# A change to a kernel

A Trainium2 kernel in raw Bass. Each change is traced through the code before it is run; then its result is given, and at the end why.

## The inputs

From the reference program:

~~~python
D_MODEL = 1024
BATCH = 1
SEQ = 512
DEPTH = 2
N_HEADS = 16
N_KV_HEADS = 2
HEAD_DIM = 64
GROUP = N_HEADS // N_KV_HEADS
ROT_DIM = HEAD_DIM // 4
ROPE_THETA = 500000.0
WINDOW = 128
BLOCK = 128
CONV_CH = D_MODEL // 2
CONV_WIDTH = 31
D_FF = -(-(8 * D_MODEL) // (3 * 256)) * 256
EPS = 1e-6
Q_W = N_HEADS * HEAD_DIM
KV_W = N_KV_HEADS * HEAD_DIM
IN_W = Q_W + 2 * KV_W + 2 * CONV_CH + 2 * D_MODEL
SPLITS = tuple(int(s) for s in np.cumsum([Q_W, KV_W, KV_W, CONV_CH, CONV_CH, D_MODEL])[:])
DEPTH_2 = 1
EXPAND = 2
D_MIX = EXPAND * D_MODEL
D_SSD = D_MIX // 2
D_SB = D_MIX - D_SSD
N_SSD_HEADS = D_SSD // HEAD_DIM
N_SB_HEADS = D_SB // HEAD_DIM
SSD_GROUPS = 2
SSD_STATE = 128
CONV_WIDTH_2 = 4
D_CONV = D_SSD + 2 * SSD_GROUPS * SSD_STATE
SSD_CHUNK = 128
SB_BLOCK = 128
D_FF_2 = -(-8 * D_MODEL // (3 * 256)) * 256
N_MOD = 6
IN_SPLITS = [int(s) for s in np.cumsum([D_SSD, D_CONV, N_SSD_HEADS, D_SB, D_SB])]
D_IN_PROJ = IN_SPLITS[-1] + D_SB
def setup_inputs(seed=0):
    out = dict(first_inputs(seed))
    for name, value in second_inputs(seed + 1).items():
        if name != "x":
            out[name + "_2"] = value
    return out
def setup_inputs(seed=0):
    import zlib
    import numpy as np
    out = dict(_drawn_inputs(seed))
    spreads = {}
    factors = {'norm_mix': 4.391,
     'q_norm': 8.0,
     'k_norm': 8.0,
     'sinks': 8.0,
     'conv_b': 2.93,
     'conv_ln_g': 5.027,
     'conv_ln_b': 5.571,
     'norm_ffn': 2.827,
     'b_ada_2': 5.878,
     'norm1_w_2': 8.0,
     'conv_b_2': 64.0,
     'd_skip_2': 200.0,
     'ssd_norm_w_2': 173.07,
     'q_norm_w_2': 80.627,
     'k_norm_w_2': 86.918,
     'norm2_w_2': 22.727}
    for name, (base, spread) in spreads.items():
        noise = np.random.default_rng([zlib.crc32(name.encode()), seed]).standard_normal(out[name].shape)
        drawn = base * np.exp(spread * noise) if base else spread * noise
        out[name] = __import__('jax').numpy.asarray(drawn.astype(out[name].dtype))
    for name, factor in factors.items():
        out[name] = (out[name] * factor).astype(out[name].dtype)
    return out
~~~

## The kernel

This version passes the check below. Parts that the changes do not touch are left out, as marked.

~~~python
import concourse.bass as bass
from concourse import mybir
from contextlib import ExitStack
F32, F32R, BF16, I32 = mybir.dt.float32, mybir.dt.float32r, mybir.dt.bfloat16, mybir.dt.int32
ACT, ALU = mybir.ActivationFunctionType, mybir.AluOpType
AX = mybir.AxisListType
P, T, D = 128, 512, 1024
KT = D // P
BLK = T // P
DEPTH = 2
HD, NH = 64, 16
FT = 22
CT, TAPS = 4, 31
EPS = 1e-6
NEG = -1.0e30
RW, RR = 4, 2
C_U, C_K, C_Q, C_V, C_GATE, C_CO, C_WO, C_GU, C_DN = 0, 8, 9, 17, 18, 34, 38, 46, 90
# ... lines 18 to 27 left out
LAYER_PARAMS, LAYER_COLS = columns([("norm_mix", KT), ("norm_ffn", KT), ("qk_gain", 9), ("sink", NH),
                                    ("conv_w", CT * TAPS), ("conv_b", CT), ("ln_g", CT), ("ln_b", CT)])
# ... lines 30 to 34 left out
CONSTS, N_CONSTS = columns([("ident", P), ("ones", P), ("halves", 64), ("later", P), ("keep", P), ("swap", P),
                            ("cos", T), ("sin", T)])
def build(nc, x_t, stream, ada, params, consts, masks, out_t):
    ctx = ExitStack()
    with ctx:
# ... lines 40 to 47 left out
        hh, hl = sb("hh", [P, KT, T], F32R), sb("hl", [P, KT, T], F32R)
# ... lines 49 to 64 left out
        with ExitStack() as region:
            q = sb("q", [P, KT, T], F32, region)
            th = sb("th", [P, 2, KT, T], F32, region)
            prob = sb("prob", [P, 2, 4, 2 * P], F32, region)
            prob_t = sb("prob_t", [P, 2, 4, P], F32, region)
            k = sb("k", [P, T], F32, region)
            v_t, v = sb("v_t", [P, T], F32, region), sb("v", [P, BLK, P], F32, region)
            glu = sb("glu", [P, CT, T + TAPS - 1], F32, region)
            conv = sb("conv", [P, CT, T], F32, region)
            q_floor, k_root, k_rstd = (sb(n, [P, w], F32, region) for n, w in (("q_floor", BLK), ("k_root", 2 * BLK), ("k_rstd", 2 * BLK)))
            q_root, q_scale, q_minus = (sb(n, [P, BLK * NH], F32, region) for n in ("q_root", "q_scale", "q_minus"))
        with ExitStack() as region:
# ... lines 77 to 79 left out
            ch = sb("ch", [P, CT, T], F32R, region)
            sb("pad_glu", [P, CT * (TAPS - 1)], F32, region)
            cl = sb("cl", [P, CT, T], F32R, region)
# ... lines 83 to 106 left out
        bank = ctx.enter_context(nc.psum_tensor("bank", [P, 8, T], F32))
# ... lines 108 to 133 left out
        turned, turned_out, pv_ready, pv_out = (stage(n) for n in ("turned", "turned_out", "pv_ready", "pv_out"))
        gate_free, gate_tanh = stage("gate_free"), stage("gate_tanh")
        conv_ready, mean_ready, centred, conv_normed = (stage(n) for n in ("conv_ready", "mean_ready", "centred", "conv_normed"))
# ... lines 137 to 155 left out
        tap_ready, tap_added = stage("tap_ready"), stage("tap_added")
        mean_out, var_out, gated = stage("mean_out"), stage("var_out"), stage("gated")
        co_ready, co_out = stage("co_ready"), stage("co_out")
        conv_summed, ln_summed = stage("conv_summed"), stage("ln_summed")
        square_sums = stage("square_sums")
        sum_ready = stage("sum_ready")
        down_ready = stage("down_ready")
        suffix_ready = stage("suffix_ready")
        v2_copied = stage("v2_copied")
        ssd_added = stage("ssd_added")
        def par_l(l, name, j=0, n=1):
            at = l * LAYER_COLS + LAYER_PARAMS[name][0] + j
            return par[:, at:at + n]
        def par_m(name, j=0, n=1, rows=P):
            at = DEPTH * LAYER_COLS + MIX_PARAMS[name][0] + j
            return par[0:rows, at:at + n]
        def cst_of(name):
            at, n = CONSTS[name]
            return cst[:, at:at + n]
        ident, ones, swap, halves = cst_of("ident"), cst_of("ones"), cst_of("swap"), cst_of("halves")
        cos, sin = cst_of("cos"), cst_of("sin")
        minus_later, keep = cst_of("later"), cst_of("keep")
        minus_ones, head_blocks = keep, swap
        SQ_MIX, SQ_QK, SQ_LN, SQ_FFN, SQ_LAYER = 0, 8, 17, 21, 29
# ... lines 180 to 187 stand in the diff
        M_DT, M_XBC, M_Z, M_SQ, M_OUT = 0, 1, 13, 21, 37
        S_NORM1, S_SSD, S_HEADS, S_NORM2 = 0, 8, 16, 32
# ... lines 190 to 202 stand in the diff
        def ssd_blocks(t):
            return range(SSD_EARLY, 22) if t == 0 else range(SSD_STEP * t + 16, SSD_STEP * t + 22)
        def ssd_tile_after(t, i):
            n = ssd_blocks(t)[i] + 1
            return n // KT - 1 if n % KT == 0 else None
        v_tmp = [root, rstd]
        within = [[tmp[:, 2, :], tmp[:, 3, :]], [cos, sin]]
        across = [tmp[:, 4, :], tmp[:, 5, :]]
        SQUARES_AFTER = {0: [], 1: [], 2: [0], 3: [1, 2]}
        EARLY_ROOT = {i: [i - 2] for i in range(4, 14)}
        LATE_ROOT = {2: [0], 3: [1], 13: [12], 14: [13], 15: [14]}
        NORMS_AT = {0: [], 1: [], 13: [11, 12]} | {i: [i - 2] for i in range(2, 13)}
        SSD_BANK = {1: 7}
        MG2 = MB + M_OUT
        END_AT = 2 * BLK * NH
        acc_of = lambda i: bank[:, 4 + i % 3, :]
        norm1_squares = [tmp[:, i, :] for i in range(6)] + [root[:, :], rstd[:, :]]
        def group(g):
            return g % 4, g // 4
        block = ctx.enter_context(nc.Block())
        @block.sync
        def _(sp):
            sp.dma_start(par[:, :], params).then_inc(params_in, 16)
            sp.dma_start(raw[:, 0, :], stream[0]).then_inc(raw_in[0], 16)
# ... lines 227 to 244 left out
        def _(pool):
# ... lines 246 to 268 left out
            for l in range(DEPTH):
# ... lines 270 to 272 left out
                for i in range(C_U + 2, C_GATE + 16):
                    c = c0 + i
                    rest(c + RW, (c + RW) % RW, (c + RW) % RR)
                    adds = ADDS_AT.get(i, 0)
# ... lines 277 to 279 left out
                done = c0 + C_GATE + 16 + RW
            rests(done, N_CHUNKS)
        @block.scalar
        def _(act):
# ... lines 284 to 294 left out
            def round_slot(c, slot, raw_slot, landed, wait_used=True):
# ... lines 296 to 298 left out
                af(wh[:, slot, :], raw[:, raw_slot, :], ACT.Copy).then_inc(hi_ready, 1)
# ... lines 300 to 315 left out
            for l in range(DEPTH):
                c0, m0, s0 = l * C_LAYER, l * M_LAYER, l * SQ_LAYER
                for t in range(KT):
# ... lines 319 to 323 left out
                    af(hh[:, t, :], x[:, t, :], ACT.Copy, scale=par_l(l, "norm_mix", t)).then_inc(hh_ready, 1)
# ... lines 325 to 328 left out
                def products(i):
                    for p in range(multiplied[0], multiplied[0] + PRODUCTS_AT[i]):
                        t, j = PRODUCTS[p]
                        act.wait_ge(glu_ready, CT * l + t + 1)
                        w = par_l(l, "conv_w", t * TAPS + j)
                        if j == 0:
                            af(conv[:, t, :], glu[:, t, 0:T], ACT.Identity, bias=par_l(l, "conv_b", t), scale=w).then_inc(tap_ready, 1)
                        else:
                            k = p - 1 - t
                            if k >= 4:
                                act.wait_ge(tap_added, N_ADDS * l + k - 3)
                            af(th[:, 0, 4 + k % 4, :], glu[:, t, j:j + T], ACT.Copy, scale=w).then_inc(tap_ready, 1)
                    multiplied[0] += PRODUCTS_AT[i]
                for t in range(CT):
# ... lines 343 to 346 left out
                    if t >= 1:
                        products(2 * t)
                        products(2 * t + 1)
                act.wait_ge(used, c0 + C_K + 1)
                round_chunk(c0 + C_K + RW)
                act.wait_ge(lin_free, m0 + M_K + 1)
                square(s0 + SQ_QK, k[:, :])
                products(C_K)
                for t in range(KT):
                    act.wait_ge(used, c0 + C_Q + t + 1)
                    round_chunk(c0 + C_Q + t + RW)
# ... lines 358 to 361 left out
                    products(C_Q + t)
                round_chunk(c0 + C_V + RW)
# ... lines 364 to 367 left out
                products(C_V)
                def gate(g):
                    act.wait_ge(gate_free, 16 * l + g + 1)
                    if g == 12:
                        act.wait_ge(tap_added, N_ADDS * (l + 1))
                    af(th[:, 1 - g // 8, g % 8, :], tmp[:, 2 + g % 2, :], ACT.Tanh, scale=0.5).then_inc(gate_tanh, 1)
                    round_chunk(c0 + C_GATE + g + RW)
                for g in range(EARLY_GATES):
                    gate(g)
                    products(C_GATE + g)
                def exps(g):
                    n, j = group(g)
                    lo = P if n == 0 else 0
                    b = 2 * (g % 2)
                    act.wait_ge(max_ready, 2 * (16 * l + g) + 1)
                    if g >= 2:
                        act.wait_ge(turned, 16 * l + g - 1)
                    for i in range(4):
                        kv, at = i // 2, n * NH + 2 * (2 * j + i % 2) + i // 2
                        af(prob[:, g % 2, i, lo:], bank[:, b + kv, (i % 2) * 2 * P + lo:(i % 2 + 1) * 2 * P], ACT.Exp,
                           bias=neg_max[:, g % 2, i:i + 1], scale=q_scale[:, at:at + 1], accum_out=den[:, g % 2, i:i + 1])
                    act.wait_ge(max_ready, 2 * (16 * l + g) + 2)
                    af(sink_exp[:, g % 2, :], sink_arg[:, g % 2, :], ACT.Exp).then_inc(exp_ready, 1)
                def merged_hi(m):
                    act.wait_ge(merged, KT * l + m + 1)
                    af(mh[:, m, :], tmp[:, 4 + m % 2, :], ACT.Copy, scale=0.5).then_inc(mh_ready, 1)
# ... lines 394 to 399 stand in the diff
                    act.wait_ge(turned, 16 * l + g + 1)
                    if g >= 1:
# ... lines 402 to 408 stand in the diff
                        for t in range(CT):
                            act.wait_ge(centred, CT * l + (t + 1 if t < 3 else CT))
                            af(tmp[:, LN_TMP[t], :], conv[:, t, :], ACT.Square).then_inc(sq_ready, 1)
                    if g == 9 - LN_EARLY:
                        act.wait_ge(var_out, l + 1)
                        af(root[:, :], tmp[:, 5, :], ACT.Sqrt).then_inc(root_ready, 1)
                    if g == 11 - LN_EARLY:
                        for t in range(CT):
                            act.wait_ge(conv_normed, CT * l + t + 1)
                            af(conv[:, t, :], conv[:, t, :], ACT.Silu, bias=par_l(l, "ln_b", t), scale=par_l(l, "ln_g", t)).then_inc(silu_ready, 1)
                    if g == 12 - LN_EARLY:
                        for t in range(CT):
                            act.wait_ge(silu_ready, CT * l + t + 1)
                            af(ch[:, t, :], conv[:, t, :], ACT.Copy).then_inc(ch_ready, 1)
                    if g >= CO_FROM:
                        merged_hi(2 * (g - CO_FROM))
# ... lines 425 to 431 stand in the diff
                for m in range(2 * (16 - CO_FROM), KT):
                    merged_hi(m)
                    if m % 2 == 0:
                        after_out(m // 2)
                for t in range(KT):
                    act.wait_ge(used, c0 + C_WO + t + 1)
                    round_chunk(c0 + C_WO + t + RW)
                    act.wait_ge(x_new, 16 * l + t + 1)
                    square(s0 + SQ_FFN + t, x[:, t, :])
                    af(hh[:, t, :], x[:, t, :], ACT.Copy, scale=par_l(l, "norm_ffn", t)).then_inc(hh_ready, 1)
                root_of_sum(2 * l + 2)
                cg, mg, pg = c0 + C_GU, l * M_LAYER + M_GU, l * FT
                with act.Fori(0, FT // 2) as i:
                    for p in range(2):
                        s = (cg + 2 * p) % RW
                        act.wait_ge(lin_free, i * 4 + (mg + 2 * p + 1))
                        af(tmp[:, 2 + p, :], tmp[:, 2 + p, :], ACT.Silu).then_inc(ffn_silu, 1)
                        round_slot(i * 4 + (cg + 2 * p + RW), s, s % RR, i * 32 + 16 * ((cg + 2 * p + RW) // RR + 1))
                        act.wait_ge(ffn_act, i * 2 + (pg + p + 1))
                        af(ah[:, bass.ts(i * 2 + p, T)], tmp[:, 4 + p, :], ACT.Copy).then_inc(ah_ready, 1)
                        s = (cg + 2 * p + 1) % RW
                        round_slot(i * 4 + (cg + 2 * p + 1 + RW), s, s % RR, i * 32 + 16 * ((cg + 2 * p + 1 + RW) // RR + 1))
                def load_ada(a):
                    if a >= 2:
# ... lines 456 to 464 left out
            def rounded_tiles(nu, shift):
                n = nu - N1
                for t in range(KT):
                    act.wait_ge(xn_ready, 8 * n + t + 1)
                    bias = {} if shift is None else {"bias": mod[:, shift + t:shift + t + 1]}
                    af(hh[:, t, :], tmp[:, 2 + t % 4, :], ACT.Copy if shift is None else ACT.Identity, **bias).then_inc(hh_ready, 1)
# ... lines 471 to 498 left out
            for t in range(KT):
# ... lines 500 to 504 left out
                if t == 0:
                    for g in range(2):
                        act.wait_ge(bn_turned, g + 1)
                        af(bn[:, g, :, :].rearrange("p a b -> p (a b)"), bank[:, 4 + g, :], ACT.Copy).then_inc(bn_out, 1)
            def copy_v(t):
# ... lines 510 to 512 left out
                af(v_tmp[t % 2][:, :], bank[:, 6, :], ACT.Copy).then_inc(v2_copied, 1)
                round_chunk(CB + B_V + t + RW)
            def put_v(t):
                act.wait_ge(v2_turned, t + 1)
                af(v2[:, :, t * P:t * P + P], bank[:, 7, :].rearrange("p (a b) -> p a b", a=BLK), ACT.Copy).then_inc(v2_out, 1)
# ... lines 518 to 539 left out
            for t in range(KT):
                act.wait_ge(y_normed, t + 1)
                af(sh_[:, t, :], z[:, t, :], ACT.Copy).then_inc(ssdh_ready, 1)
# ... lines 543 to 559 left out
            def heads_out(t):
                act.wait_ge(o_ready, t + 1)
                af(hh[:, t, :], bank[:, 7, :], ACT.Copy).then_inc(oh_ready, 1)
# ... lines 563 to 587 left out
            for t in range(KT):
                act.wait_ge(x_new, XN + t + 1)
                square(SB + S_NORM2 + t, x[:, t, :])
                af(x_gained[:, t, :], x[:, t, :], ACT.Copy, scale=mod_gain[:, 1, t:t + 1]).then_inc(gained, 1)
# ... lines 592 to 595 left out
            with act.Fori(0, FT // 2) as i:
                for p in range(2):
# ... lines 598 to 603 left out
                    af(ah[:, bass.ts(i * 2 + p, T)], tmp[:, 4 + p, :], ACT.Copy).then_inc(ah_ready, 1)
# ... lines 605 to 607 left out
        def _(dve):
# ... lines 609 to 635 left out
            for l in range(DEPTH):
                c0, m0 = l * C_LAYER, l * M_LAYER
                def gained_rest(nu, t, gain):
                    dve.wait_ge(hh_ready, 8 * nu + t + 1)
                    stt(hl[:, t, :], x[:, t, :], gain, hh[:, t, :].bitcast(F32), ALU.mult, ALU.subtract).then_inc(hl_ready, 1)
# ... lines 641 to 647 left out
                if l == 0:
# ... lines 649 to 653 left out
                    nc.vector.tensor_copy(ident_bf[:, :], ident).then_inc(consts_ready, 1)
                    dve.wait_ge(consts_ready, 1)
                link(ts(neg_sink[:, :], par_l(l, "sink", 0, NH), -1.0, None, ALU.mult))
                ts(par_l(l, "conv_w", 0, CT * TAPS), par_l(l, "conv_w", 0, CT * TAPS), 0.5, None, ALU.mult)
# ... lines 658 to 661 left out
                own = [(0, j) for j in range(SPLIT, TAPS)] + [(t, j) for t in (2, 3) for j in range(TAPS)]
                tapped = [0]
                def taps(n):
                    for t, j in own[tapped[0]:tapped[0] + n]:
                        w, acc = par_l(l, "conv_w", t * TAPS + j), bank[:, max(5, 4 + t), :]
                        if j == (0 if t else SPLIT):
                            link(ts(acc, glu[:, t, j:j + T], w, None, ALU.mult))
                        else:
                            link(stt(acc, glu[:, t, j:j + T], w, acc, ALU.mult, ALU.add))
                        if j == TAPS - 1 and t:
                            ts(conv[:, t, :], acc, par_l(l, "conv_b", t), None, ALU.add).then_inc(conv_ready, 1)
                    tapped[0] += n
                def join_split():
                    dve.wait_ge(tap_added, N_ADDS * l + SPLIT - 1)
                    tt(conv[:, 0, :], conv[:, 0, :], bank[:, 5, :], ALU.add).then_inc(conv_ready, 1)
                for t in range(CT):
                    ma = M_U + 2 * t
                    dve.wait_ge(used, c0 + C_U + 2 * t + 1)
                    if t >= 2:
                        dve.wait_ge(glu_ready, CT * l + t - 1)
                    tt(tmp[:, 2 + t % 2, :], bank[:, ma % 4, :], rstd[:, :], ALU.mult).then_inc(lin_free, 1)
                    if t >= 1:
                        dve.wait_ge(glu_ready, CT * l + t)
                        taps(TAPS_U[2 * t - 2])
                    dve.wait_ge(used, c0 + C_U + 2 * t + 2)
                    tt(tmp[:, 5, :], bank[:, (ma + 1) % 4, :], rstd[:, :], ALU.mult).then_inc(lin_free, 1)
                    dve.wait_ge(half_tanh, CT * l + t + 1)
                    dve.wait_ge(lin_free, m0 + ma + 2)
                    stt(glu[:, t, TAPS - 1:], tmp[:, 2 + t % 2, :], 1.0, tmp[:, 5, :], ALU.add, ALU.mult).then_inc(glu_ready, 1)
                    if t >= 1:
                        taps(TAPS_U[2 * t - 1])
                dve.wait_ge(used, c0 + C_K + 1)
                tt(k[:, :], bank[:, M_K % 4, :], rstd[:, :], ALU.mult).then_inc(lin_free, 1)
                dve.wait_ge(glu_ready, CT * l + CT)
                taps(5)
                def turned_q(t):
                    dve.wait_ge(q_swapped, KT * l + t + 1)
                    dve.wait_ge(lin_free, m0 + M_Q[t] + 1)
                    tt(q[:, t, :], q[:, t, :], bank[:, M_SWAP[t] % 4, :], ALU.subtract).then_inc(lin_free, 1)
                for t in range(KT):
                    dve.wait_ge(used, c0 + C_Q + t + 1)
# ... lines 703 to 710 left out
                        invert(k_rstd[:, :], k_root[:, :])
                        nc.vector.tensor_copy(tmp[:, 2, :].rearrange("p (a b) -> p a b", b=HD), k_rstd[:, :].unsqueeze(2).to_broadcast([P, 2 * BLK, HD])).then_inc(k_wide, 1)
                    if t == 2:
                        dve.wait_ge(k_spread, l + 1)
                        dve.wait_ge(lin_free, m0 + M_K + 1)
                        stt(k[:, :], k[:, :], par_l(l, "qk_gain", 0), bank[:, M_KSPREAD % 4, :], ALU.mult, ALU.mult).then_inc(lin_free, 1)
                    if t == 3:
                        dve.wait_ge(k_swapped, l + 1)
                        tt(tmp[:, 3, :], bank[:, M_KSWAP % 4, :], sin, ALU.mult).then_inc(lin_free, 1)
                        link(tt(k[:, :], k[:, :], cos, ALU.mult))
                        tt(k[:, :], k[:, :], tmp[:, 3, :], ALU.add).then_inc(k_ready, 1)
                    taps(TAPS_Q[t])
                dve.wait_ge(used, c0 + C_V + 1)
                tt(v_t[:, :], bank[:, M_V % 4, :], rstd[:, :], ALU.mult).then_inc(lin_free, 1)
                turned_q(KT - 1)
                taps(4)
                def gate(g, b):
                    dve.wait_ge(used, c0 + C_GATE + g + 1)
                    if g >= 2:
                        dve.wait_ge(gate_tanh, 16 * l + g - 1)
                    tt(tmp[:, 2 + g % 2, :], bank[:, b, :], rstd[:, :], ALU.mult).then_inc(gate_free, 1)
                gate(0, M_SWAP[6] % 4)
                dve.wait_ge(vt_turned, l + 1)
# ... lines 734 to 743 stand in the diff
                    n, j = group(g)
                    lo, b, s = (P if n == 0 else 0), 2 * (g % 2), g % 2
                    pairs_of = lambda ap: ap.rearrange("p (c t) -> p c t", c=2)
                    of_heads = lambda ap: pairs_of(ap)[:, :, 2 * j:2 * j + 2]
                    dve.wait_ge(scores_ready, 16 * l + g + 1)
                    link(nc.vector.reduce_max(row_max[:, s, :], bank[:, b:b + 2, :].rearrange("p a (c d) -> p (a c) d", c=2)[:, :, lo:], AX.X))
                    minus = q_minus[:, n * NH + 4 * j:n * NH + 4 * j + 4].rearrange("p (t c) -> p c t", c=2)
                    link(tt(pairs_of(row_max[:, s, :]), pairs_of(row_max[:, s, :]), minus, ALU.mult))
                    tt(pairs_of(neg_max[:, s, :]), pairs_of(row_max[:, s, :]), of_heads(neg_sink[:, :]), ALU.min).then_inc(max_ready, 1)
                    dve.wait_ge(max_ready, 2 * (16 * l + g) + 1)
                    tt(pairs_of(sink_arg[:, s, :]), of_heads(par_l(l, "sink", 0, NH)), pairs_of(neg_max[:, s, :]), ALU.add).then_inc(max_ready, 1)
                def normalise(g):
                    (n, j), s = group(g), g % 2
                    lo = P if n == 0 else 0
                    dve.wait_ge(exp_ready, 16 * l + g + 1)
                    link(tt(den[:, s, :], den[:, s, :], sink_exp[:, s, :], ALU.add))
                    link(nc.vector.reciprocal(rden[:, s, :], den[:, s, :]))
                    w = 2 * P - lo
                    tt(prob[:, s, :, lo:], prob[:, s, :, lo:], rden[:, s, :].unsqueeze(2).to_broadcast([P, 4, w]), ALU.mult).then_inc(probs_ready, 1)
                def gate_attention(m):
                    dve.wait_ge(gate_tanh, 16 * l + m + 1)
                    stt(q[:, m, :], th[:, 1, m, :], 1.0, q[:, m, :], ALU.add, ALU.mult).then_inc(gated, 1)
                def out_rest(t):
                    dve.wait_ge(ch_ready, CT * l + t + 1)
                    tt(cl[:, t, :], conv[:, t, :], ch[:, t, :].bitcast(F32), ALU.subtract).then_inc(cl_ready, 1)
                def gate_conv(m, b):
                    if m % 2:
                        dve.wait_ge(used, c0 + C_CO + m // 2 + 1)
                    else:
                        dve.wait_ge(co_ready, KT // 2 * l + m // 2 + 1)
                    dve.wait_ge(gate_tanh, 16 * l + 8 + m + 1)
                    stt(th[:, 0, m, :], th[:, 0, m, :], 1.0, bank[:, b, :], ALU.add, ALU.mult).then_inc(co_out, 1)
                def merge(m):
                    dve.wait_ge(co_out, KT * l + m + 1)
                    dve.wait_ge(gated, KT * l + m + 1)
                    if m >= 2:
                        dve.wait_ge(mh_ready, KT * l + m - 1)
                        dve.wait_ge(ml_ready, KT * l + m - 1)
                    tt(tmp[:, 4 + m % 2, :], th[:, 0, m, :], q[:, m, :], ALU.add).then_inc(merged, 1)
                def merged_rest(m):
                    dve.wait_ge(mh_ready, KT * l + m + 1)
                    stt(ml[:, m, :], tmp[:, 4 + m % 2, :], 0.5, mh[:, m, :].bitcast(F32), ALU.mult, ALU.subtract).then_inc(ml_ready, 1)
                maxima(0)
                normalise(0)
                for g in range(16):
                    if g == 7 - LN_EARLY:
                        dve.wait_ge(mean_ready, l + 1)
                        ts(tmp[:, 5, :], bank[:, 6, :], -1.0 / (CT * P), None, ALU.mult).then_inc(mean_out, 1)
                    if g == 9 - LN_EARLY:
                        dve.wait_ge(ln_summed, l + 1)
                        ts(tmp[:, 5, :], bank[:, 6, :], 1.0 / (CT * P), EPS, ALU.mult, ALU.add).then_inc(var_out, 1)
                    if g < 15:
                        maxima(g + 1)
                    if g == 6 - LN_EARLY:
                        dve.wait_ge(tap_added, N_ADDS * (l + 1))
                        dve.wait_ge(conv_ready, (CT - 1) * (l + 1))
                        tt(tmp[:, 4, :], conv[:, 0, :], conv[:, 1, :], ALU.add)
                        link(tt(tmp[:, 5, :], conv[:, 2, :], conv[:, 3, :], ALU.add))
                        tt(tmp[:, 5, :], tmp[:, 4, :], tmp[:, 5, :], ALU.add).then_inc(conv_summed, 1)
                    if g == 7 - LN_EARLY:
                        dve.wait_ge(mean_out, l + 1)
                        for t in range(CT):
                            tt(conv[:, t, :], conv[:, t, :], tmp[:, 5, :], ALU.add).then_inc(centred, 1)
                    if g == 8 - LN_EARLY:
                        dve.wait_ge(sq_ready, l * SQ_LAYER + SQ_LN + CT)
                        tt(tmp[:, 0, :], tmp[:, 0, :], tmp[:, 1, :], ALU.add)
                        link(tt(tmp[:, 4, :], tmp[:, 4, :], tmp[:, 5, :], ALU.add))
                        tt(tmp[:, 0, :], tmp[:, 0, :], tmp[:, 4, :], ALU.add).then_inc(sq_used, CT)
                    if g == 10 - LN_EARLY:
                        invert(tmp[:, 5, :], root[:, :])
                    if g == 11 - LN_EARLY:
                        for t in range(CT):
                            tt(conv[:, t, :], conv[:, t, :], tmp[:, 5, :], ALU.mult).then_inc(conv_normed, 1)
                    if g in (4, 8, 12):
                        dve.wait_ge(pv_out, 16 * l + g)
                        gate_attention(g // 2 - 2)
                        gate_attention(g // 2 - 1)
                    if g < CO_FROM:
                        normalise(g + 1)
# ... lines 823 to 829 stand in the diff
                        if m:
                            merged_rest(m - 2)
                            merged_rest(m - 1)
                        merge(m)
                        gate_conv(m + 1, 6)
                        if g < 15:
                            normalise(g + 1)
                        merge(m + 1)
                merged_rest(KT - 4)
                merged_rest(KT - 3)
                dve.wait_ge(pv_out, 16 * l + 16)
                gate_attention(KT - 2)
                gate_attention(KT - 1)
                gate_conv(KT - 2, 1)
                merge(KT - 2)
                gate_conv(KT - 1, 4)
                merge(KT - 1)
                merged_rest(KT - 2)
                merged_rest(KT - 1)
                for t in range(KT):
                    dve.wait_ge(used, c0 + C_WO + t + 1)
                    tt(x[:, t, :], x[:, t, :], bank[:, t % 4, :], ALU.add).then_inc(x_new, 1)
                    if t >= 1:
                        add_square(l * SQ_LAYER + SQ_FFN, t - 1)
# ... lines 854 to 917 left out
            rests_of(N1, lambda t: stt(tmp[:, 2 + t % 4, :], x[:, t, :], mod_gain[:, 0, t:t + 1], bank[:, 5, :], ALU.mult, ALU.mult),
                     lambda t: stt(hl[:, t, :], tmp[:, 2 + t % 4, :], mod[:, t:t + 1], hh[:, t, :].bitcast(F32), ALU.add, ALU.subtract))
# ... lines 920 to 1060 left out
            def heads_out(t):
                dve.wait_ge(oh_ready, t + 1)
                tt(hl[:, t, :], bank[:, 7, :], hh[:, t, :].bitcast(F32), ALU.subtract).then_inc(ol_ready, 1)
# ... lines 1064 to 1088 left out
            rests_of(N2, shifted, lambda t: tt(hl[:, t, :], tmp[:, 2 + t % 4, :], hh[:, t, :].bitcast(F32), ALU.subtract))
# ... lines 1090 to 1110 left out
        def _(pe):
# ... lines 1112 to 1117 left out
            def tile(c, slot, b, xh, xl, before=lambda kk: None):
                pe.wait_ge(lo_ready, c + 1)
                for kk in range(KT):
                    before(kk)
                    last = three(bank[:, b, :], slot, kk, xh[:, kk, :], xl[:, kk, :], kk == 0, kk == KT - 1)
                last.then_inc(used, 1)
# ... lines 1124 to 1141 left out
            def four_tiles(c, banks, before):
                for kk in range(6):
                    before(kk)
                    for s, b in enumerate(banks):
                        if kk == 0:
                            pe.wait_ge(lo_ready, c + s + 1)
                        three(bank[:, b, :], (c + s) % RW, kk, hh[:, kk, :], hl[:, kk, :], kk == 0, False)
                before(6)
                before(7)
                for s, b in enumerate(banks):
                    for kk in (6, 7):
                        last = three(bank[:, b, :], (c + s) % RW, kk, hh[:, kk, :], hl[:, kk, :], False, kk == 7)
                    last.then_inc(used, 1)
            pe.wait_ge(consts_in, 16)
            for l in range(DEPTH):
                c0, m0, s0 = l * C_LAYER, l * M_LAYER, l * SQ_LAYER
                def lin(c, m, before=lambda kk: None):
                    if m >= 4:
                        pe.wait_ge(lin_free, m0 + m - 3)
                    elif l:
# ... lines 1162 to 1164 left out
                    tile(c, c % RW, m % 4, hh, hl, before)
# ... lines 1166 to 1175 left out
                def swap_q(t):
                    pe.wait_ge(lin_free, m0 + max(M_SWAP[t] - 3, M_Q[t] + 1))
                    mm(bank[:, M_SWAP[t] % 4, :], swap, tmp[:, 4 + t % 2, :], start=True, stop=True).then_inc(q_swapped, 1)
# ... lines 1179 to 1184 left out
                for t in range(1, 2 * CT):
                    lin(c0 + C_U + t, M_U + t)
                lin(c0 + C_K, M_K)
                lin(c0 + C_Q, M_Q[0])
                head_sums(0)
                if l == 0:
                    pe.wait_ge(tables_in, 16)
                for t in range(1, KT):
                    lin(c0 + C_Q + t, M_Q[t])
                    head_sums(t)
                    swap_q(t - 1)
                    if t == 2:
                        pe.wait_ge(k_wide, l + 1)
                        pe.wait_ge(lin_free, m0 + M_KSPREAD - 3)
                        for n in range(BLK):
                            last = mm(bank[:, M_KSPREAD % 4, n * P:n * P + P], tmp[:, 2, n * P:n * P + P], ident, start=True, stop=True)
                        last.then_inc(k_spread, 1)
                    if t == 3:
                        pe.wait_ge(lin_free, m0 + M_KSPREAD + 1)
                        pe.wait_ge(lin_free, m0 + M_KSWAP - 3)
                        mm(bank[:, M_KSWAP % 4, :], swap, k[:, :], start=True, stop=True).then_inc(k_swapped, 1)
                lin(c0 + C_V, M_V)
                head_sums(KT)
                swap_q(KT - 1)
                pe.wait_ge(lin_free, m0 + M_SWAP[6] + 1)
                tile(c0 + C_GATE, (c0 + C_GATE) % RW, M_SWAP[6] % 4, hh, hl)
                pe.wait_ge(lin_free, m0 + M_V + 1)
                for b in range(BLK):
                    last = nc.tensor.transpose(bank[:, M_VT % 4, b * P:b * P + P], v_t[:, b * P:b * P + P], ident)
# ... lines 1214 to 1220 stand in the diff
                    if g == 0:
                        pe.wait_ge(consts_ready, 1)
                        pe.wait_ge(k_ready, l + 1)
                        pe.wait_ge(lin_free, m0 + M_VT + 1)
                        pe.wait_ge(gate_free, 16 * l + 1)
                    if g == 1:
                        pe.wait_ge(gate_free, 16 * l + EARLY_GATES)
                    if g >= 2:
                        pe.wait_ge(exp_ready, 16 * l + g - 1)
                    for kv in range(2):
                        mm(bank[:, b + kv, :], ident_bf[:, :], win_mask[:, :], start=True, stop=False)
                    for i in range(2):
                        c = i * 2 * P
                        for kv in range(2):
                            half = slice(HD * kv, HD * kv + HD)
                            last = mm(bank[:, b + kv, c + lo:c + 2 * P], q[half, 2 * j + i, n * P:n * P + P],
                                      k[half, (n - 1) * P + lo:n * P + P], start=False, stop=i == 1)
                    last.then_inc(scores_ready, 1)
                def out(m, b):
                    c = c0 + C_CO + m // 2
                    pe.wait_ge(lo_ready, c + 1)
                    if m == 0:
                        pe.wait_ge(gate_free, 16 * l + 16)
                    elif b == 6:
                        pe.wait_ge(co_out, KT * l + m)
                    for kk in range(CT):
                        if m == 0:
                            pe.wait_ge(cl_ready, CT * l + kk + 1)
# ... lines 1249 to 1266 stand in the diff
                    if g >= CO_FROM:
                        out(2 * (g - CO_FROM), 6)
                    pe.wait_ge(probs_ready, 16 * l + g + 1)
                    if g:
# ... lines 1271 to 1290 stand in the diff
                    for w in range(1 if n == 0 else 0, 2):
                        for kv in range(2):
                            half = slice(HD * kv, HD * kv + HD)
                            last = mm(bank[half, 7, 0:2 * P], v[:, n - 1 + w, half], prob_t[:, w, 2 * kv:2 * kv + 2, :].rearrange("p a b -> p (a b)"),
                                      start=w == (1 if n == 0 else 0), stop=w == 1)
                    last.then_inc(pv_ready, 1)
                out(KT - 2, 1)
                out(KT - 1, 4)
                def with_merged(kk):
                    pe.wait_ge(ml_ready, KT * l + kk + 1)
                pe.wait_ge(exp_ready, 16 * l + 16)
                for m in range(KT):
                    if m == 1:
                        pe.wait_ge(co_out, KT * (l + 1) - 1)
                    if m >= 4:
                        pe.wait_ge(x_new, 16 * l + m - 3)
                    c = c0 + C_WO + m
                    tile(c, c % RW, m % 4, mh, ml, with_merged if m == 0 else lambda kk: None)
                cg, mg = c0 + C_GU, m0 + M_GU
                for s in range(4):
                    pe.wait_ge(x_new, 16 * l + 4 + (M_GU + s) % 4 + 1)
                    tile(cg + s, (cg + s) % RW, (M_GU + s) % 4, hh, hl,
                         (lambda kk: pe.wait_ge(hl_ready, 16 * l + 8 + kk + 1)) if s == 0 else lambda kk: None)
                    if s == 0:
                        sum_of_squares(s0 + SQ_FFN + KT - 1)
                with pe.Fori(1, FT // 2) as i:
                    for s in range(4):
                        pe.wait_ge(lin_free, i * 4 + (mg + s - 3))
                        tile(i * 4 + (cg + s), (cg + s) % RW, (M_GU + s) % 4, hh, hl)
# ... lines 1320 to 1345 left out
            def lin(c, m, before=lambda kk: None):
                pe.wait_ge(lin_free, m - 3)
                tile(c, c % RW, m % 4, hh, hl, before)
            pe.wait_ge(x_new, XN)
            four_tiles(CB + B_DT, [(MB + i) % 4 for i in range(4)], lambda kk: pe.wait_ge(hl_ready, 8 * N1 + kk + 1))
            for i in range(4, XT + 1):
                if i == 7:
                    pe.wait_ge(dt_ready, 1)
                    for w, src in enumerate((dt_t[0:NH, :], acs_t[0:NH, :])):
                        for b in range(BLK):
                            last = turn(bank[:, 7, (w * BLK + b) * NH:(w * BLK + b + 1) * NH], src[:, b * P:b * P + P], ident[0:NH, 0:NH])
                    last.then_inc(dt_turned, 1)
                if i == 9:
                    pe.wait_ge(dt_acs_ready, 1)
                    mm(bank[:, 7, END_AT:END_AT + BLK * NH], ident[:, P - 1:P].to_broadcast([P, P]),
                       dt_acs[:, 1, :, :].rearrange("p a b -> p (a b)"), start=True, stop=True).then_inc(end_ready, 1)
                lin(CB + B_DT + i, MB + i)
            def turn_xs(u):
# ... lines 1364 to 1366 left out
                for i in range(4):
                    last = turn(bank[:, 4 + u % 4, i * P:i * P + P], xc[:, 4 * hf + i, b * P:b * P + P], ident)
# ... lines 1369 to 1378 left out
            for t in range(KT):
                if t == 1:
                    pe.wait_ge(xc_ready, XT)
                    for g in range(2):
                        for b in range(BLK):
                            last = turn(bank[:, 4 + g, b * P:b * P + P], xc[:, 8 + g, b * P:b * P + P], ident)
# ... lines 1385 to 1403 left out
            def running(t):
# ... lines 1405 to 1409 left out
                for e, rows in enumerate(head_rows):
                    at = rows.start + 2 * t + e
                    last = mm(bank[:, e, :], ident[rows, at:at + 1].to_broadcast([NH, P]), acs_t[rows, :], start=True, stop=True)
# ... lines 1413 to 1415 left out
            def turn_v(t):
# ... lines 1417 to 1419 left out
                for b in range(BLK):
                    last = turn(bank[:, 7, b * P:b * P + P], v_tmp[t % 2][:, b * P:b * P + P], ident)
                last.then_inc(v2_turned, 1)
            def half_v(h):
# ... lines 1424 to 1431 left out
                for kk in range((h % 2) * 4, (h % 2) * 4 + 4):
                    last = three(bank[:, 6, :], c % RW, kk, hh[:, kk, :], hl[:, kk, :], kk == 0, kk == KT - 1)
# ... lines 1434 to 1474 left out
            for i in range(16):
# ... lines 1476 to 1483 left out
                tile(c, c % RW, (MB + M_SQ + 1 + i) % 4, hh, hl, last_y if i == 0 else lambda kk: None)
# ... lines 1485 to 1565 left out
            for t in range(KT):
# ... lines 1567 to 1571 left out
                tile(c, c % RW, (MB + M_OUT + t) % 4, hh, hl, (lambda kk: pe.wait_ge(ol_ready, kk + 1)) if t == 0 else lambda kk: None)
# ... lines 1573 to 1579 left out
            with pe.Fori(1, FT // 2) as i:
                for s in range(4):
                    pe.wait_ge(lin_free, i * 4 + (MG2 + s - 3))
                    tile(i * 4 + (cg + s), (cg + s) % RW, s, hh, hl)
# ... lines 1584 to 1592 left out
def arrange(inputs):
# ... lines 1594 to 1605 left out
    for l in range(DEPTH):
        w = f["w_in"][l]
        at = np.cumsum([0, NH * HD, P, P, CT * P, CT * P, D, D])
        wq, wk, wv, wu, wug, wga, wgb = (w[:, a:b] for a, b in zip(at[:-1], at[1:]))
        co = tiles(f["w_conv_out"][l][:, pairs]).reshape(4, 2, P, CT * P).transpose(0, 2, 1, 3).reshape(4, P, D)
# ... lines 1611 to 1615 left out
        cols += [col(f["norm_mix"][l]), col(f["norm_ffn"][l]), two(f["k_norm"][l]), np.repeat(two(f["q_norm"][l]), 8, axis=1),
                 np.broadcast_to(f["sinks"][l][None], (P, NH)),
                 f["conv_w"][l].reshape(TAPS, CT, P).transpose(2, 1, 0).reshape(P, CT * TAPS),
# ... lines 1619 to 1638 left out
    put("ident", np.eye(P))
# ... lines 1640 to 1681 left out
~~~

## The check

Each version is built for the chip and then run in the instruction-level simulator with its race detector on. The run must end, and the outputs must be finite and agree with the reference within bounds. A version can fail by a data race, a semaphore race, a deadlock, NaN or inf, wrong values, a read of memory that it has not written, or a refusal by the build. The simulator fills memory that was never written with NaN and refuses most reads of bytes that still belong to an earlier tile. The race detector takes semaphore waits and drains, with what follows from them, as order. Queue order serves between TensorE's matmuls and transposes, except in the row-tile case below; on another engine it does not order a compute instruction's write after an earlier compute instruction's read, whatever the distance. It also counts as data races, when nothing orders them, two engines on one PSUM bank and 32-partition quadrant, reads included; two matmuls from different row tiles of one tiling mode into one bank and quadrant; and two Pool instructions in which different Q7 cores both read or both write the same 16 partitions, the cores being counted from each operand's start partition. A wait on an engine's compute instruction covers its earlier compute instructions. Most reads of SBUF or PSUM bytes last written under another tensor's name are refused, padding included.

## Change 1, to the kernel above

~~~diff
--- before.py
+++ after.py
@@ -180,8 +180,8 @@
         M_U, M_K, M_KSPREAD, M_KSWAP, M_V, M_VT, M_GU, M_LAYER = 0, 8, 14, 17, 26, 28, 29, 73
         M_Q = [9, 10, 12, 15, 18, 20, 22, 24]
         M_SWAP = [11, 13, 16, 19, 21, 23, 25, 27]
-        EARLY_GATES = 3
-        CO_FROM = 16 - EARLY_GATES
+        EARLY_GATES = 2
+        CO_FROM = 13
         ROOTS = 5
         KSUM, QSUM = 4, 16
         CB, MB, SB, RB = C_BLOCK2, DEPTH * M_LAYER, DEPTH * SQ_LAYER, ROOTS * DEPTH
@@ -190,13 +190,13 @@
         N1, N2 = 2 * DEPTH, 2 * DEPTH + 1
         XN = 16 * DEPTH
         SSD_EARLY, SSD_STEP = 14, 6
-        TAPS_U, TAPS_Q = [2, 3, 4, 4, 4, 4], [4, 4, 3, 3, 5, 5, 5, 5]
-        SPLIT, LN_EARLY = 16, 2
+        TAPS_U, TAPS_Q = [2, 3, 2, 0, 5, 5], [5, 4, 3, 4, 5, 5, 6, 6]
+        SPLIT, LN_EARLY = 24, 2
         PRODUCTS = [(0, j) for j in range(SPLIT)] + [(1, j) for j in range(TAPS)]
         N_ADDS = len(PRODUCTS) - 2
-        PRODUCTS_AT = {2: 3, C_K: 2, C_Q: 4, C_V: 2, C_GATE: 2, C_GATE + 1: 2, C_GATE + 2: 1}
+        PRODUCTS_AT = {2: 3, C_K: 2, C_Q: 4, C_V: 4, C_GATE: 2, C_GATE + 1: 3, C_GATE + 2: 2, C_GATE + 3: 2, C_GATE + 4: 2}
         PRODUCTS_AT |= {i: 2 for i in range(3, C_K)} | {i: 3 for i in range(C_Q + 1, C_V)}
-        ADDS_AT = {2: 1, C_K: 2, C_V: 2, C_GATE: 2, C_GATE + 1: 2, C_GATE + 2: 2}
+        ADDS_AT = {2: 1, C_K: 2, C_V: 4, C_GATE: 2, C_GATE + 1: 2, C_GATE + 2: 2, C_GATE + 3: 2, C_GATE + 4: 2}
         ADDS_AT |= {i: 2 for i in range(3, C_K)} | {i: 3 for i in range(C_Q, C_V)}
         LN_TMP = [0, 1, 4, 5]
         PAIRS = NH // 2
@@ -394,6 +394,7 @@
                 def after_out(i):
                     act.wait_ge(used, c0 + C_CO + i + 1)
                     round_chunk(c0 + C_CO + i + RW)
+                products(C_GATE + 2)
                 exps(0)
                 for g in range(16):
                     n, j = group(g)
@@ -402,7 +403,7 @@
                         act.wait_ge(pv_ready, 16 * l + g)
                     if n > 0:
                         af(prob_t[:, 0, :, :], bank[:, 4, :].rearrange("p (a b) -> p a b", a=4), ACT.Copy)
-                    af(prob_t[:, 1, :, :], bank[:, 5, :].rearrange("p (a b) -> p a b", a=4), ACT.Copy).then_inc(turned_out, 1)
+                    af(prob_t[:, 1, :, :], bank[:, 5 if n else 4, :].rearrange("p (a b) -> p a b", a=4), ACT.Copy).then_inc(turned_out, 1)
                     if g < 15:
                         exps(g + 1)
                     if g == 7 - LN_EARLY:
@@ -425,7 +426,12 @@
                         merged_hi(2 * (g - CO_FROM) + 1)
                         after_out(g - CO_FROM)
                     else:
-                        gate(g + EARLY_GATES)
+                        if g == 0:
+                            gate(2)
+                            products(C_GATE + 3)
+                        gate(g + 3)
+                        if g == 0:
+                            products(C_GATE + 4)
                     act.wait_ge(pv_ready, 16 * l + g + 1)
                     af(q[:, 2 * j:2 * j + 2, n * P:n * P + P],
                        bank[:, 7, 0:2 * P].rearrange("p (a b) -> p a b", a=2), ACT.Copy).then_inc(pv_out, 1)
@@ -734,10 +740,8 @@
                 nc.vector.tensor_copy(v[:, :, :], bank[:, M_VT % 4, :].rearrange("p (a b) -> p a b", a=BLK)).then_inc(lin_free, 1)
                 invert(q_scale[:, :], q_root[:, :])
                 ts(q_minus[:, :], q_scale[:, :], -1.0, None, ALU.mult)
-                taps(5)
+                taps(4)
                 gate(1, M_V % 4)
-                taps(5)
-                gate(2, M_SWAP[7] % 4)
                 taps(len(own) - tapped[0])
                 join_split()
                 def maxima(g):
@@ -823,7 +827,9 @@
                         if g == 12 - LN_EARLY:
                             for t in range(CT):
                                 out_rest(t)
-                        gate(g + EARLY_GATES, 6)
+                        if g == 0:
+                            gate(2, 6)
+                        gate(g + 3, 6 if g else 5)
                     else:
                         m = 2 * (g - CO_FROM)
                         gate_conv(m, 6)
@@ -1214,7 +1220,6 @@
                 last.then_inc(vt_turned, 1)
                 tile(c0 + C_GATE + 1, (c0 + C_GATE + 1) % RW, M_V % 4, hh, hl)
                 pe.wait_ge(lin_free, m0 + M_SWAP[7] + 1)
-                tile(c0 + C_GATE + 2, (c0 + C_GATE + 2) % RW, M_SWAP[7] % 4, hh, hl)
                 def scores(g):
                     n, j = group(g)
                     lo, b = (P if n == 0 else 0), 2 * (g % 2)
@@ -1249,18 +1254,18 @@
                         last = three(bank[:, b, :], c % RW, (m % 2) * CT + kk, ch[:, kk, :], cl[:, kk, :], kk == 0, kk == CT - 1)
                     last.then_inc(used if m % 2 else co_ready, 1)
                 scores(0)
-                pe.wait_ge(conv_ready, (CT - 1) * l + 2)
-                tile(c0 + C_GATE + EARLY_GATES, (c0 + C_GATE + EARLY_GATES) % RW, 6, hh, hl)
+                pe.wait_ge(conv_ready, (CT - 1) * l + 1)
+                tile(c0 + C_GATE + 2, (c0 + C_GATE + 2) % RW, 6, hh, hl)
                 pe.wait_ge(root_ready, ROOTS * l + 3)
                 for g in range(16):
                     n, j = group(g)
                     if g == 7 - LN_EARLY:
                         pe.wait_ge(conv_summed, l + 1)
-                        pe.wait_ge(gate_free, 16 * l + g + EARLY_GATES)
+                        pe.wait_ge(gate_free, 16 * l + g + 3)
                         mm(bank[:, 6, :], ones, tmp[:, 5, :], start=True, stop=True).then_inc(mean_ready, 1)
                     if g == 9 - LN_EARLY:
                         pe.wait_ge(sq_used, s0 + SQ_LN + CT)
-                        pe.wait_ge(gate_free, 16 * l + g + EARLY_GATES)
+                        pe.wait_ge(gate_free, 16 * l + g + 3)
                         mm(bank[:, 6, :], ones, tmp[:, LN_TMP[0], :], start=True, stop=True).then_inc(ln_summed, 1)
                     if g < 15:
                         scores(g + 1)
@@ -1271,20 +1276,21 @@
                         pe.wait_ge(turned_out, 16 * l + g)
                     for w in range(1 if n == 0 else 0, 2):
                         for i in range(4):
-                            last = nc.tensor.transpose(bank[:, 4 + w, i * P:i * P + P], prob[:, g % 2, i, w * P:w * P + P], ident)
+                            last = nc.tensor.transpose(bank[:, 4 + w if n else 4, i * P:i * P + P], prob[:, g % 2, i, w * P:w * P + P], ident)
                     last.then_inc(turned, 1)
                     if g == 7 - LN_EARLY:
                         pe.wait_ge(mean_out, l + 1)
                     if g == 9 - LN_EARLY:
                         pe.wait_ge(var_out, l + 1)
-                    if 1 <= g < CO_FROM:
-                        pe.wait_ge(gate_free, 16 * l + g + EARLY_GATES)
-                        c = c0 + C_GATE + g + EARLY_GATES
-                        tile(c, c % RW, 6, hh, hl)
-                    if g >= CO_FROM:
-                        out(2 * (g - CO_FROM) + 1, 6)
                     if g == 0:
                         pe.wait_ge(conv_ready, (CT - 1) * (l + 1))
+                        tile(c0 + C_GATE + 3, (c0 + C_GATE + 3) % RW, 5, hh, hl)
+                    elif g < CO_FROM:
+                        pe.wait_ge(gate_free, 16 * l + g + 3 - (g == 1))
+                        c = c0 + C_GATE + g + 3
+                        tile(c, c % RW, 6, hh, hl)
+                    else:
+                        out(2 * (g - CO_FROM) + 1, 6)
                     pe.wait_ge(turned_out, 16 * l + g + 1)
                     if g >= 1:
                         pe.wait_ge(pv_out, 16 * l + g)
~~~

### Trace

1. Hunks in order.
 - Constants: EARLY_GATES 3 to 2, CO_FROM fixed at 13.
 - Tap schedule: SPLIT 16 to 24; TAPS_U, TAPS_Q, PRODUCTS_AT and ADDS_AT change (semaphores tap_ready, tap_added, conv_ready; accumulator banks 5, 6, 7).
 - ScalarE: `products(C_GATE + 2)` moves before exps(0). The g = 0 copy of prob_t reads bank 4. Gates 2 and 3 and products(C_GATE + 3), products(C_GATE + 4) run in trip 0.
 - VectorE: taps(4), one early gate fewer; in trip 0 gate(2, 6) and gate(3, 5).
 - TensorE: the early tile for gate 2 into M_SWAP[7] % 4 is removed. Gate 2 goes to bank 6 after conv_ready 3l + 1.
 - TensorE: the gate_free waits use the literal 3.
 - TensorE: n = 0 transposes go to bank 4. Gate 3 goes to bank 5 in trip 0, later gates to bank 6, with `g + 3 - (g == 1)` as the wait.

2. Products: 24 + 31 = 55, so N_ADDS = 53. PRODUCTS_AT sums to 3 + 10 + 2 + 4 + 21 + 4 + 2 + 3 + 2 + 2 + 2 = 55, which matches. Each key is called: C_GATE and C_GATE + 1 by `for g in range(EARLY_GATES)`, the other three in the moved calls.

3. Adds: does ADDS_AT reach 53? The keys give 1 + 2 + 4 + 2 + 2 + 2 + 2 + 2 = 17, plus range(3, C_K) = 10, plus range(C_Q, C_V) = 24, total 51. The former table gives 11 + 10 + 24 = 45, and the former N_ADDS was 47 - 2 = 45, so the former sum matched exactly. The new one is 2 short. Key C_GATE + 1 has 3 products but 2 adds, and the old final catch-up (1 product, 2 adds) is gone. The Pool lines that consume `adds` are left out (277 to 279). If they perform `adds` additions, tap_added ends at 51 in layer 0, and `dve.wait_ge(tap_added, N_ADDS * (l + 1))` in trip g = 6 - 2 = 4 wants 53. Pool's layer 1 additions need products that ScalarE issues only after layer 0, so that wait would never be met.

4. Does anything stop earlier, before trip 4? join_split wants SPLIT - 1 = 23 adds; the adds through i = 12 give 25, so it passes. products(C_GATE + 2) holds p = 49, 50, so k = 47, 48, wanting 44 and 45; adds through i = 19 total 45. products(C_GATE + 3) wants up to 47, and i = 20 gives 47 once gate(2) has rounded its chunk. products(C_GATE + 4) wants 48 and 49; i = 21 gives 49 after gate(3)'s rounding. These close, so trips 0 and 1 are reached.

5. VectorE taps: own has 7 + 62 = 69 taps. TAPS_U uses 2 + 3 + 2 + 0 + 5 + 5 = 17, then 5, TAPS_Q 38, 4 and 4, total 68. The remaining one is issued by `taps(len(own) - tapped[0])`. Closed.

6. Bank 6 for gate 2: the t = 2 accumulator is `max(5, 4 + t)` = 6. The order of own gives t = 2, then t = 3, then the join on conv_ready, so 3l + 1 means t = 2 has left bank 6. This closes by `pe.wait_ge(conv_ready, (CT - 1) * l + 1)`.

7. Bank 5 for gate 3: the split accumulator is read by join_split, the third conv_ready increment. `pe.wait_ge(conv_ready, (CT - 1) * (l + 1))` stands before the tile, and the trip 0 transposes now stay in bank 4. The write side closes. Bank 7 for the t = 3 accumulator is covered by the same wait, before the first pv matmul.

8. Trip 0 in bank 4: group(0) = (0, 0), so n = 0, w = 1 only, and `4 + w if n else 4` gives 4. ScalarE reads `5 if n else 4` = 4 after turned. In trip 1, `pe.wait_ge(turned_out, 16 * l + g)` = 1 covers that read before bank 4 is rewritten. Closed.

9. Who orders the VectorE read of bank 5 by gate(3, 5) before the next TensorE write there? group(1) = (1, 0), so n = 1, and trip 1 transposes write banks 4 and 5, all four quadrants. For l = 0, before them TensorE performs: scores(2), which waits exp_ready 1; `pe.wait_ge(probs_ready, 16 * l + g + 1)` = 2; turned_out 1. Earlier, scores(1) waited gate_free 2, and the end of trip 0 waited turned_out 1.

10. VectorE order in trip 0: maxima(1), then `if g < CO_FROM: normalise(g + 1)`, which increments probs_ready to 2, then gate(2, 6), then `gate(g + 3, 6 if g else 5)`. So probs_ready 2 comes before the bank 5 read and cannot cover it. Gate 3's own completion is gate_free 4.

11. Could another wait carry gate_free 4 indirectly? ScalarE waits gate_free 4 in its gate(3), but this comes after turned_out 1 and exps(1), whose exp_ready 2 is what normalise(1) needs. pv_out 1 comes after ScalarE's gate(3), but TensorE waits for pv_out only `if g >= 1`, after the trip 1 transposes. The trip 1 wait `gate_free, 16 * l + g + 3 - (g == 1)` is 3, also after the transposes. It covers gate 2 in bank 6 and not gate 3. Nothing printed orders the read before the write.

12. Timing in trip 1: when probs_ready reaches 2, TensorE is free to begin the eight transposes while VectorE runs gate(2, 6) and then gate(3, 5). The bank 5 transposes can land before or during the read, so gate 3 may also take transposed probabilities. The Trainium skill's PSUM page says a TensorE write and a VectorE access to one bank and quadrant must be kept apart by a semaphore and that the hardware does not arbitrate. The missing edge is structural, so it is absent on every schedule.

13. Remaining places: trip 1's tile for gate 4 goes to bank 6 with gate_free 3, after gate(2, 6) has read; closed. Trip 2's tile for gate 5 waits gate_free 5; closed. The mean matmul in trip 5 waits gate_free 8, which is gate 7, the last bank 6 reader; closed.

14. Weighing: two faults. The unordered pair on bank 5 (VectorE gate 3 read, TensorE trip 1 transposes) is met in trips 0 and 1 of layer 0 from printed lines alone. The add shortfall of 2 would block VectorE at trip 4, later, and rests on left-out Pool lines. The forecast is a data race on PSUM bank 5, ahead of the hang.

Verdict before the run: it fails with a data race (chance of passing: 3 in 100).

### Result

The version failed with a data race.

~~~text
PsumBankConflict: PSUM bank conflict (core 0): DVE READ(bank) and the earlier PE WRITE(bank) both use PSUM bank 5, partitions 0-31, and nothing orders them: the earlier instruction is PE instruction #616 and engine DVE is only synchronized with PE instructions through #602.
Prior Instruction I-6890 :  PE Matmult out=[dt.float32@bank_set+2688:[[4096, 128], [1, 128]]] in=[dt.float32@cst_set:[[1728, 128], [1, 128]], dt.float32@prob_set+1408:[[2048, 128], [1, 128]]] start_tensor_calc=True stop_tensor_calc=True is_transpose=True tile_size=(128, 128) tile_position=(0, 0) 
Current Instruction I-3714 : DVE TensorTensor wait:S[gate_tanh]>=2 out=[dt.float32@tmp_set+1536:[[3072, 128], [1, 512]]] in=[dt.float32@bank_set+2560:[[4096, 128], [1, 512]], dt.float32@rstd_set:[[512, 128], [1, 512]]] op=AluOpType.mult  update:S[gate_free]++1
~~~

## Trying a fix

Steps 9 to 11 found it: PE #616 is a trip 1 transpose into bank 5; the DVE read is gate 3, with DVE synchronized only through #602. TensorE needs gate_free 4 before those transposes. Step 3's likely shortfall of two adds is mended at C_GATE + 4, after the last products.

~~~diff
--- before.py
+++ after.py
@@ -197,5 +197,5 @@
         PRODUCTS_AT = {2: 3, C_K: 2, C_Q: 4, C_V: 4, C_GATE: 2, C_GATE + 1: 3, C_GATE + 2: 2, C_GATE + 3: 2, C_GATE + 4: 2}
         PRODUCTS_AT |= {i: 2 for i in range(3, C_K)} | {i: 3 for i in range(C_Q + 1, C_V)}
-        ADDS_AT = {2: 1, C_K: 2, C_V: 4, C_GATE: 2, C_GATE + 1: 2, C_GATE + 2: 2, C_GATE + 3: 2, C_GATE + 4: 2}
+        ADDS_AT = {2: 1, C_K: 2, C_V: 4, C_GATE: 2, C_GATE + 1: 2, C_GATE + 2: 2, C_GATE + 3: 2, C_GATE + 4: 4}
         ADDS_AT |= {i: 2 for i in range(3, C_K)} | {i: 3 for i in range(C_Q, C_V)}
         LN_TMP = [0, 1, 4, 5]
@@ -1275,4 +1275,6 @@
                     if g:
                         pe.wait_ge(turned_out, 16 * l + g)
+                    if g == 1:
+                        pe.wait_ge(gate_free, 16 * l + 4)
                     for w in range(1 if n == 0 else 0, 2):
                         for i in range(4):
~~~

The fourth gate_free increment follows the bank 5 read and depends on nothing that TensorE does in trip 1, so the wait closes the race without a cycle. ADDS_AT now sums to 53, equal to N_ADDS, and all 55 products are issued before gate(4) rounds its chunk, so the last four adds can finish. The left-out Pool lines and layer 1 entry remain the risk, but the other printed bank handovers close. Chance of passing: 83 in 100.

The patched version passed the check.

The run confirms that both hunks together pass; the patched version was not run on a chip. The patch cures the race. It gives up an overlap: trip 1's bank 4 transposes, which never needed gate 3's read, also wait for it, and the later `gate_free` 3 wait becomes redundant. The `ADDS_AT` hunk guesses at left-out Pool lines and was not tested alone, so its need is not proven.

## Why change 1 failed

The deciding rule, in the check and the message, is that two engines on one bank and quadrant need an order. The Trainium skill's PSUM page says the hardware does not arbitrate: a collision raises an error and readers mostly get wrong data. A transpose landing first would also replace gate 3's sums. Before the change, gates 3 to 15 all used bank 6, where a `gate_free` wait stood before each next write. A chip would be exposed to harm; not run.

The trace in hindsight. Steps 9 to 11 decided it and hold: no wait that TensorE reached before the trip 1 transposes covered `gate_free` 4. Step 3's second fault, `ADDS_AT` summing to 51 against `N_ADDS` = 53, rested on left-out Pool lines, as the trace said. The patched version sums to 53. The failing run stopped at the race, so the hang that step 3 predicted was never seen.

To carry over. When a PSUM tile is moved to a bank that the next loop trip rewrites, check that the writer, where it runs on another engine than the reader, waits, directly or through a chain of waits, on the completion of the reader's instruction or of a later compute instruction or drain on the reader's engine, since an earlier signal from the same engine does not cover it. When a schedule table is retuned, compare its sum with the count that later waits demand.
